# A change to a kernel

A Trainium2 kernel in raw Bass. Each change is traced through the code before it is run; then its result is given, and at the end why.

## The inputs

From the reference program:

~~~python
D_MODEL = 1024
BATCH = 1
SEQ = 512
DEPTH = 1
DEC_BATCH = 8
DEC_SEQ = 1
PAST_LEN = 1024
PAGE_SIZE = 128
MIX_WIDTH = D_MODEL
CONV_CH = MIX_WIDTH // 2
CONV_K = 31
HEAD_DIM = 64
N_HEADS = (MIX_WIDTH - CONV_CH) // HEAD_DIM
N_KV = 2
GQA_R = N_HEADS // N_KV
ROT_DIM = HEAD_DIM // 4
ROPE_THETA = 500000.0
CMP_LEN = 32
CMP_STRIDE = 16
CMP_HIDDEN = 2 * HEAD_DIM
SEL_BLOCK = 64
N_SEL = 16
WINDOW = 512
Q_BLOCK = 64
D_FF = 4 * D_MODEL
N_IN = 2 * CONV_CH + N_HEADS * HEAD_DIM + 6 * N_KV * HEAD_DIM + 3 * N_HEADS
EPS = 1e-6
NEG = -1e30
kernel_name = 'hymba_conformer_nsa_decode_step'
~~~

The reference program's inputs, by name, type and shape:

~~~text
x_prompt: float32 [1, 512, 1024]
x_sample: float32 [8, 1, 1024]
cache_k_cmp: float32 [1, 80, 128, 2, 64]
cache_v_cmp: float32 [1, 80, 128, 2, 64]
cache_k_sel: float32 [1, 80, 128, 2, 64]
cache_v_sel: float32 [1, 80, 128, 2, 64]
cache_k_win: float32 [1, 8, 512, 2, 64]
cache_v_win: float32 [1, 8, 512, 2, 64]
cache_conv: float32 [1, 8, 30, 512]
page_table: int32 [8, 8]
g_pre_mix: float32 [1, 1024]
w_in: float32 [1, 1024, 2328]
conv_w: float32 [1, 31, 512]
conv_b: float32 [1, 512]
conv_ln_g: float32 [1, 512]
conv_ln_b: float32 [1, 512]
cmp_k_w1: float32 [1, 32, 64, 128]
cmp_k_b1: float32 [1, 128]
cmp_k_w2: float32 [1, 128, 64]
cmp_k_pe: float32 [1, 32, 64]
cmp_v_w1: float32 [1, 32, 64, 128]
cmp_v_b1: float32 [1, 128]
cmp_v_w2: float32 [1, 128, 64]
cmp_v_pe: float32 [1, 32, 64]
w_out: float32 [1, 1024, 1024]
g_post_mix: float32 [1, 1024]
g_pre_ffn: float32 [1, 1024]
w_up: float32 [1, 1024, 4096]
w_down: float32 [1, 4096, 1024]
g_post_ffn: float32 [1, 1024]
~~~

## The kernel

This version passes the check below. Parts that the changes do not touch are left out, as marked.

~~~python
from contextlib import ExitStack
import numpy as np
import concourse.bass as bass
from concourse import mybir
F32 = mybir.dt.float32
F32R = mybir.dt.float32r
BF16 = mybir.dt.bfloat16
I32 = mybir.dt.int32
U32 = mybir.dt.uint32
ALU = mybir.AluOpType
ACT = mybir.ActivationFunctionType
AX = mybir.AxisListType
P = 128
D = 1024
KT = D // P
TP = 512
NS = 8
T = TP + NS
HT = T // 2
QT = TP // P
CH = 512
CT = CH // P
TAPS = 31
HD = 64
NH = 8
G = 2
# ... lines 27 to 31 left out
STRIDE = 16
NCH_S = PAST // STRIDE
NCH_P = TP // STRIDE
# ... lines 35 to 41 left out
V_GPRE, V_CB, V_LG, V_LB, V_GPOST, V_GPRE2, V_GPOST2 = 0, 8, 12, 16, 20, 28, 36
V_B1, V_CW, V_PE = 44, 46, 46 + CT * TAPS
N_VEC = V_PE + 32
C_ID, C_PERM, C_COS, C_SIN = 0, 128, 256, 256 + T
# ... lines 46 to 53 left out
C_J = C_OV + 16
C_CI = C_J + 14
C_PAR = C_CI + 2
N_C = C_PAR + 2
ROPE = (1, 0, 1, 0, 1, 0, 1, 1, 1, 1)
TOKSLOT = {0: 0, 1: 1, 2: 2, 4: 3}
# ... lines 60 to 65 left out
TV_SUM, TV_XC = 3, 4
TV_NRM = TV_XC + CT + 1
def hymba_step(nc, A):
    ctx = ExitStack()
    with ctx:
        def psum(name):
            return ctx.enter_context(nc.psum_tensor(name, [P, 2, 512], F32))
        def sem(name):
            return ctx.enter_context(nc.semaphore(name))
# ... lines 75 to 86 left out
        def sb(name, shape, dt=F32):
            return ctx.enter_context(nc.sbuf_tensor(name, shape, dt))
# ... lines 89 to 91 left out
        wL = [sb(f"wL{i}", [P, BW], F32R) for i in range(2)]
        vec = sb("vec", [P, N_VEC])
        ones = sb("ones", [P, 2, P])
# ... lines 95 to 100 stand in the diff
            [("cH", [P, CT, T], F32R), ("cL", [P, CT, T], F32R)],
            [("hcp", [P, 2, P], F32), ("ysm", [P, T], F32), ("ctmp", [P, CT, NS, TAPS], F32)],
# ... lines 103 to 107 left out
        cH, cL, hcp, ysm, ctmp = (a[n] for n in ("cH", "cL", "hcp", "ysm", "ctmp"))
        oH, oL, od = b["oH"], b["oL"], b["od"]
        rks, rkw = ([b[n][:, i, :] for i in range(2)] for n in ("rks", "rkw"))
        actH = [(cH if k < CT else oH)[:, k % CT, :] for k in range(KT)]
        actL = [(cL if k < CT else oL)[:, k % CT, :] for k in range(KT)]
# ... lines 113 to 123 left out
        ffn = [("hH", [P, 16, T], F32R), ("hL", [P, 16, T], F32R), ("fs", [P, KT, T], F32),
               ("r2", [P, T], F32), ("r4", [P, T], F32),
               ("rl0", [P, T], F32), ("rl1", [P, T], F32), ("h20", [P, T], F32), ("h21", [P, T], F32)]
        inproj = [("sg", [P, T], F32), ("zr0", [P, T], F32), ("zr1", [P, T], F32), ("zr2", [P, T], F32),
# ... lines 128 to 135 stand in the diff
                ("rawc0", [P, 2048], F32), ("rawc1", [P, 2048], F32),
                ("hc0", [P, XW], F32), ("hc1", [P, XW], F32)]
        attn = [("KTb0", [P, 1536], F32), ("KTb1", [P, 1536], F32), ("PT", [P, 832], F32), ("PTn", [8, 128], F32),
# ... lines 139 to 147 left out
        tail = [("mixT", [P, KT, T], F32)]
        out = {}
        with ExitStack() as pre:
            for name, shape, dt in base:
                out[name] = pre.enter_context(nc.sbuf_tensor(name, shape, dt))
            with ExitStack() as scope:
                for name, shape, dt in cmp_:
# ... lines 155 to 161 stand in the diff
        for name, shape, dt in ffn:
# ... lines 163 to 171 stand in the diff
        (KTb0, KTb1, PT, PTn, Ss, Sw, Pd, Sc0, pnT, im1, im2, sb0, tj, tg, gB, nw, dsm, Qc, Qpad,
         Pb0, Pb1, Pb2, PTb0, PTb1, Pc0, Pc1, PcT, smc, smx, sms, smr) = (out[n] for n, _, _ in attn)
# ... lines 174 to 177 left out
        def C(c0, n, p0=0, p1=P):
            return cst[p0:p1, c0 - C_PERM:c0 - C_PERM + n]
        PA, PB, PR, PS = psum("PA"), psum("PB"), psum("PR"), psum("PS")
        PZ = [PA, PB]
        s_vec, s_cst, s_x, s_misc, s_wg, s_pt, s_us = (sem(n) for n in (
            "vec_loaded", "const_loaded", "x_loaded", "w2_loaded", "wg_loaded", "pt_loaded", "us_loaded"))
        s_raw = [sem(f"block_loaded{i}") for i in range(2)]
        s_whi, s_split, s_wgs = sem("block_hi"), sem("block_split"), sem("wg_split")
        s_init, s_initd, s_idx = sem("pool_init"), sem("dve_init"), sem("idx_ready")
        s_grp = sem("group_done")
        s_gmm = sem("gates_done")
        s_sq, s_st, s_std, s_rinv = sem("squared"), sem("mean_fed"), sem("std_ready"), sem("rinv_ready")
        s_nt, s_nh, s_nl = sem("norm_tmp"), sem("norm_hi"), sem("norm_lo")
        s_sig, s_u, s_z = sem("sigmoid_ready"), sem("glu_ready"), sem("z_ready")
        s_rot, s_rot2, s_t1, s_rope = sem("rot_done"), sem("rot_used"), sem("cos_done"), sem("roped")
        s_tok, s_tokA, s_tokD, s_kzc = sem("tok_done"), sem("tok_evac_act"), sem("tok_evac_dve"), sem("kz_copied")
        s_gt, s_gtt, s_gtk = sem("gates_sig"), sem("gates_turned"), sem("gates_ready")
        s_out = sem("stores_done")
# ... lines 196 to 202 stand in the diff
        s_kt, s_ktA, s_ktD, s_sc = sem("k_turned"), sem("k_evac_act"), sem("k_evac_dve"), sem("scores_done")
        s_q = sem("q_padded")
        s_dA, s_dV, s_dP = sem("dec_act"), sem("dec_dve"), sem("dec_pe")
        s_dpv = sem("dec_pv")
        s_cS, s_cX, s_cP, s_cT, s_cE = (sem(n) for n in ("pc_scores", "pc_exp", "pc_probs", "pc_turned", "pc_evac"))
        s_cV = sem("pc_dve")
# ... lines 209 to 215 stand in the diff
        s_tv, s_ta, s_tp = sem("tail_dve"), sem("tail_act"), sem("tail_pe")
        s_evt = sem("tile_evacuated")
        s_scaled, s_res = sem("branch_scaled"), sem("residual_added")
        s_r = sem("mlp_scale_step")
        s_h2, s_hh, s_hl = sem("h_squared"), sem("h_hi"), sem("h_lo")
        s_fz = sem("fs_zeroed")
        s_y = sem("y_ready")
# ... lines 223 to 226 left out
        def _(sp):
            sp.dma_start(vec[:, :], A["vecs"]).then_inc(s_vec, 16)
# ... lines 229 to 236 stand in the diff
                sp.dma_start(wraw[slot][:, :], A_wblk[bass.ds(b, 1)].rearrange("o p n -> (o p) n"))\
                    .then_inc(s_raw[slot], 16)
            with sp.Fori(1, 6) as i:
                for s in range(2):
                    sp.wait_ge(s_split, 2 * i + s - 1)
                    load(s, 2 * i + s)
            sp.wait_ge(s_split, SPLITS(10))
            sp.dma_start(wraw[0][:, :], A_wblk[12]).then_inc(s_raw[0], 16)
            for b in (13, 14):
                sp.wait_ge(s_pcm, b - 12)
                sp.dma_start(wraw[b % 2][:, :], A_wblk[b]).then_inc(s_raw[b % 2], 16)
            with sp.Fori(0, (N_BLOCKS - 15) // 2) as i:
                for e in range(2):
                    sp.wait_ge(s_split, 12 + 2 * i + e)
                    load(1 - e, 15 + 2 * i + e)
            for k in range(KT):
                sp.wait_ge(s_y, k + 1)
                sp.dma_start(A["y_fm"][:, k, :], xT[:, k, :]).then_inc(s_out, 16)
            sp.wait_ge(s_out, 16 * (KT + 4))
            sp.wait_ge(s_tokst, 16 * 10)
            sp.wait_ge(s_kcd, 16 * 2)
# ... lines 258 to 269 stand in the diff
            pool.wait_ge(s_init, 6)
            def split(b, s, raw_count, n_split, free_sem=None, free_count=0):
                pool.wait_ge(s_raw[s], raw_count)
                if free_sem is not None:
                    pool.wait_ge(free_sem, free_count)
                pool.tensor_tensor(wH[s][:, :], wraw[s][:, :], zero[:, :].broadcast_to([P, BW]), ALU.add)\
                    .then_inc(s_whi, 1)
                pool.wait_ge(s_whi, n_split)
                pool.tensor_tensor(wL[s][:, :], wraw[s][:, :], wH[s][:, :].bitcast(F32), ALU.subtract)\
                    .then_inc(s_split, 1)
            pools_c = [A["pool_kc"], A["pool_vc"]]
            def gather(u):
                kv, pr = divmod(u, 4)
                if u >= 2:
                    pool.wait_ge(s_xt, 4 * (u - 1))
                pool.indirect_dma_start(rawc[u % 2][:, :], None, pools_c[kv],
                                        bass.IndirectOffsetOnAxis(ap=idx[:, pr:pr + 1], axis=0))\
# ... lines 287 to 294 stand in the diff
            gather(4)
            gather(5)
            gather(6)
            split(2, 0, 32, 3, s_cmm, 4)
            gather(7)
# ... lines 300 to 305 stand in the diff
                    split(2 * i + s, s, 16 * i + 16, 2 * i + s + 1, s_grp, 4 * i + 2 * s - 6)
            pool.wait_ge(s_wg, 16)
            pool.tensor_copy(wgH[:, :], wg[:, :]).then_inc(s_wgs, 1)
            pool.wait_ge(s_wgs, 1)
            pool.tensor_tensor(wgL[:, :], wg[:, :], wgH[:, :].bitcast(F32), ALU.subtract).then_inc(s_wgs, 1)
# ... lines 311 to 325 stand in the diff
                kv, b = divmod(i, NS)
                pool.indirect_dma_start(rks[i % 2][:, :], None, pools_s[kv],
# ... lines 328 to 343 left out
            for k in range(KT):
                pool.wait_ge(s_scaled, k + 1)
                pool.tensor_tensor(xT[:, k, :], xT[:, k, :], mixT[:, k, :], ALU.add).then_inc(s_res, 1)
# ... lines 347 to 350 left out
            for k in range(KT):
                pool.wait_ge(s_scaled, KT + k + 1)
                pool.tensor_tensor(xT[:, k, :], xT[:, k, :], fs[:, k, :], ALU.add).then_inc(s_y, 1)
        @block.scalar
        def _(act):
# ... lines 356 to 364 left out
            def root(norm):
                act.wait_ge(s_st, KT * (norm + 1))
                act.activation(rb[:, :].rearrange("p (a b) -> p a b", a=2), PS[:, :, 0:HT], ACT.Sqrt,
                               bias=epsc[:, :]).then_inc(s_std, 1)
            def x_evac(u, i):
                act.wait_ge(s_xt, 4 * u + i + 1)
                act.activation(XH[u % 2][:, 2 * i:2 * i + 2, 0:256],
                               PR[:, i % 2, :].rearrange("p (j n) -> p j n", j=2), ACT.Copy).then_inc(s_xh, 1)
            def gelu(u):
                kv = u // 4
                act.wait_ge(s_cmm, u + 1)
                act.wait_ge(s_bias, kv + 1)
                if u >= 2:
                    act.wait_ge(s_w2m, u - 1)
                act.activation(hc[u % 2][:, 0:256], PA[:, u % 2, 0:256], ACT.Gelu_apprx_tanh,
                               bias=biasc[:, kv:kv + 1]).then_inc(s_gelu, 1)
            act.wait_ge(s_vec, 32)
            for u in range(8):
# ... lines 383 to 385 left out
                if pr == 0:
                    act.wait_ge(s_pei, 2)
                    act.activation(XH[u % 2][:, :, 256:258], vec[:, V_PE + 16 * kv:V_PE + 16 * kv + 16]
                                   .rearrange("p (a j) -> p j a", a=2), ACT.Copy).then_inc(s_pe, 1)
                for i in range(4):
                    x_evac(u, i)
                if 2 <= u < 6:
                    act.wait_ge(s_x, 16)
                    for k in (2 * u - 4, 2 * u - 3):
                        if k >= 2:
                            act.wait_ge(s_st, k - 1)
                        act.activation(sq[k % 2][:, :], xT[:, k, :], ACT.Square).then_inc(s_sq, 1)
                if u == 6:
                    act.wait_ge(s_init, 6)
# ... lines 400 to 411 stand in the diff
                dst = vtok[:, (c - 3) // 2] if c in (3, 5) else ktok[:, TOKSLOT[c]]
                act.activation(dst[:, 0:QT, :], PS[:, 0, :].rearrange("p (t d) -> p t d", t=QT), ACT.Copy)\
                    .then_inc(s_tokA, 1)
            def store_tok(c):
                act.wait_ge(s_tokA, c + 1)
                act.wait_ge(s_tokD, c + 1)
                src = vtok[:, (c - 3) // 2] if c in (3, 5) else ktok[:, TOKSLOT[c]]
                act.dma_start(A["p_rows"][c].rearrange("(t p) d -> p t d", p=P), src[:, 0:QT, :])\
                    .then_inc(s_kcd if c < 2 else s_tokst, 16)
                dst = A["s_rows"][c] if c < 4 else A["s_win"][c - 4][:, WIN - 1, :]
                act.dma_start(dst, src[0:NS, QT, :]).then_inc(s_tokst, 16)
            def kz_copies(bi, kfi):
                act.wait_ge(s_rope, kfi + 1)
                for g in range(G):
# ... lines 426 to 432 stand in the diff
                        act.wait_ge(s_grp, n + 1)
                        if n >= 2:
# ... lines 435 to 437 left out
                else:
                    z = n - 8
                    act.wait_ge(s_grp, n + 1)
                    if z >= 3:
# ... lines 442 to 451 stand in the diff
                        kz_copies(1, 2)
# ... lines 453 to 459 left out
            act.dma_start(A["pconv"], uP[:, :, TP:TP + TAPS - 1]).then_inc(s_out, 16)
# ... lines 461 to 480 stand in the diff
                if b >= 2:
                    act.wait_ge(s_sc, b - 1)
                act.wait_ge(s_kt, 3 * b + 1)
# ... lines 484 to 504 stand in the diff
            act.wait_ge(s_dV, DV_CMAX)
            act.activation(Sc0[:, 0:63], PB[0:64, 1, 0:63], ACT.Exp, bias=dsm[:, 0:1], accum_out=dsm[:, 1:2])\
# ... lines 507 to 511 left out
            act.activation(Ss[:, 0:PAST + 1], Ss[:, 0:PAST + 1], ACT.Exp, bias=dsm[:, 8:9], accum_out=dsm[:, 9:10])\
# ... lines 513 to 518 stand in the diff
            for g in range(G):
                h = slice(g * HD, (g + 1) * HD)
                act.activation(oH[h, :, TP:T],
                               PS[h, 0, 0:64].rearrange("p (b g r) -> p g r b", b=NS, g=G)[:, g], ACT.Copy)\
                    .then_inc(s_dA, 1)
            for i in range(QT):
# ... lines 525 to 527 left out
                act.activation(PcT[:, :, i * P:(i + 1) * P],
                               PR[:, i % 2, 0:256].rearrange("p (a q) -> p a q", a=2), ACT.Copy).then_inc(s_cE, 1)
            for s in range(N_UNITS + 2):
                if s < N_UNITS:
# ... lines 532 to 535 left out
                    act.activation(Pb[s % 3][:, 0:(i + 1) * P], PZ[s // 2 % 2][:, s % 2, 0:(i + 1) * P], ACT.Exp,
                                   bias=smx[:, s:s + 1], accum_out=sms[:, s:s + 1]).then_inc(s_ex, 1)
# ... lines 538 to 580 left out
        def _(dve):
# ... lines 582 to 592 left out
            for i, X in enumerate((XH[0], XH[1], XL[0], XL[1])):
                ins = dve.memset(X[:, :, 256:XW].bitcast(U32), 0)
# ... lines 595 to 600 left out
            for u in range(8):
                kv, pr = divmod(u, 4)
                if pr == 0:
                    dve.wait_ge(s_pel, 2)
                    dve.wait_ge(s_pe, kv + 1)
                    dve.tensor_tensor(XL[u % 2][:, :, 256:258], vec[:, V_PE + 16 * kv:V_PE + 16 * kv + 16]
                                      .rearrange("p (a j) -> p j a", a=2), XH[u % 2][:, :, 256:258].bitcast(F32),
                                      ALU.subtract).then_inc(s_pec, 1)
                for i in range(4):
                    c = slice(2 * i, 2 * i + 2)
                    dve.wait_ge(s_xh, 4 * u + i + 1)
                    dve.tensor_tensor(XL[u % 2][:, c, 0:256], PR[:, i % 2, :].rearrange("p (j n) -> p j n", j=2),
                                      XH[u % 2][:, c, 0:256].bitcast(F32), ALU.subtract).then_inc(s_xl, 1)
                if pr == 1:
                    dve.wait_ge(s_cmm, u)
                    dve.tensor_tensor(biasc[:, kv:kv + 1], PA[:, (u - 1) % 2, 256:257],
                                      vec[:, V_B1 + kv:V_B1 + kv + 1], ALU.add).then_inc(s_bias, 1)
# ... lines 618 to 621 left out
                if u >= 6:
                    for k in range(4 * (u - 6), 4 * (u - 5)):
                        if k >= 2:
                            dve.wait_ge(s_nl, k - 1)
                        dve.scalar_tensor_tensor(out=sq[k % 2][:, :], in0=xT[:, k, :],
                                                 scalar=vec[:, V_GPRE + k:V_GPRE + k + 1], in1=rb[:, :],
                                                 op0=ALU.mult, op1=ALU.mult).then_inc(s_nt, 1)
                        if k >= 1:
                            norm_lo(k - 1)
# ... lines 631 to 640 stand in the diff
            last = {}
            def conv(t, n):
                for _ in range(n):
                    k = taps_done[t]
                    if k == TAPS:
                        return
                    taps_done[t] += 1
                    w = vec[:, V_CW + t * TAPS + k:V_CW + t * TAPS + k + 1]
                    for hf in range(2):
                        c0 = hf * 256
                        src, dst = uP[:, t, k + c0:k + c0 + 256], yC[:, t, c0:c0 + 256]
                        if k == 0:
                            ins = dve.tensor_scalar(dst, src, w, vec[:, V_CB + t:V_CB + t + 1], ALU.mult, ALU.add)
                        else:
                            dve.wait_ge(s_tap, last[t, hf])
                            ins = dve.scalar_tensor_tensor(out=dst, in0=src, scalar=w, in1=dst, op0=ALU.mult,
                                                           op1=ALU.add)
# ... lines 658 to 663 stand in the diff
                nrope[0] += 1
                dve.wait_ge(s_z, z + 1)
                if j >= 1:
                    dve.wait_ge(s_rope, j)
                dve.tensor_tensor(t1[:, :], zr[z % 3][:, :], C(C_COS, T), ALU.mult).then_inc(s_t1, 1)
                dve.wait_ge(s_rot, j + 1)
                dve.tensor_tensor(t2[:, :].rearrange("p (a b) -> p a b", a=2), PR[:, :, 0:HT],
                                  C(C_SIN, T).rearrange("p (a b) -> p a b", a=2), ALU.mult).then_inc(s_rot2, 1)
                dve.wait_ge(s_t1, j + 1)
                dve.wait_ge(s_rot2, j + 1)
# ... lines 674 to 679 stand in the diff
                dve.tensor_tensor(dst, t1[:, :], t2[:, :], ALU.add).then_inc(s_rope, 1)
# ... lines 681 to 684 left out
            for n in range(N_Z + 2):
                if n < 8:
                    if n % 2 == 1:
# ... lines 688 to 692 left out
                        dve.tensor_tensor(uP[:, t, TAPS - 1 + HT:TAPS - 1 + TP], PB[:, 1, 0:TP - HT], sg[:, HT:TP],
                                          ALU.mult).then_inc(s_u, 1)
# ... lines 695 to 698 left out
                else:
                    z = n - 8
                    if 1 <= z <= 10 and ROPE[z - 1]:
# ... lines 702 to 736 stand in the diff
                dve.tensor_copy(kcBD[h, g * 32:(g + 1) * 32], PS[h, 0, g * 32:(g + 1) * 32]).then_inc(s_w2e, 1)
            dve.wait_ge(s_w2m, 10)
            for rr in range(2):
# ... lines 740 to 750 stand in the diff
                if b >= 2:
                    dve.wait_ge(s_sc, b - 1)
                dve.wait_ge(s_kt, 3 * b + 2)
                dve.tensor_copy(KTb[b % 2][:, 512:1024], PR[:, 1, :]).then_inc(s_ktD, 1)
# ... lines 755 to 758 left out
            for g in range(G):
                h = slice(g * HD, (g + 1) * HD)
                src = qT[h, :, TP:T]
# ... lines 762 to 778 stand in the diff
                nv[0] += 1
# ... lines 780 to 816 left out
            for bi, S_, n_, o, na in ((1, Sw, WIN, 4, 4), (0, Ss, PAST, 8, 5)):
# ... lines 818 to 820 left out
                v(dve.tensor_scalar(S_[:, 0:n_ + 1], S_[:, 0:n_ + 1], dsm[:, o + 3:o + 4], gB[:, 1 + bi:2 + bi],
                                    ALU.mult, ALU.mult))
                v(dve.tensor_scalar(nw[:, bi, :], C(C_BM, 8, 0, 64), S_[:, n_:n_ + 1], None, ALU.mult))
            assert nv[0] == DV_P
# ... lines 825 to 830 stand in the diff
                v(dve.tensor_tensor(oL[h, :, TP:T],
                                    PS[h, 0, 0:64].rearrange("p (b g r) -> p g r b", b=NS, g=G)[:, g],
                                    oH[h, :, TP:T].bitcast(F32), ALU.subtract))
            nc_ = [0]
            def cv(ins):
                ins.then_inc(s_cV, 1)
# ... lines 837 to 943 left out
        def _(pe):
# ... lines 945 to 950 left out
            def group(s, c, pz, src_h, src_l, k0=0, first=True, last=True, nk=KT):
# ... lines 952 to 969 left out
            def turn_unit(u):
                pe.wait_ge(s_rc[u % 2], 16 * (u // 2 + 1))
                raw = rawc[u % 2][:, :].rearrange("p (g n) -> p g n", g=G)
                for i in range(4):
# ... lines 974 to 976 left out
                    for jj in range(2):
                        for g in range(G):
                            jp = 2 * i + jj
                            mm = pe.transpose(PR[:, f % 2, (jj * 2 + g) * P:(jj * 2 + g + 1) * P],
                                              raw[:, g, jp * P:(jp + 1) * P], ident[:, :])
                    mm.then_inc(s_xt, 1)
            def cmp_mm(u):
# ... lines 984 to 992 left out
                for t in range(16):
                    w = slice(t * P, (t + 1) * P)
                    sh = t // 8
                    for i, (W_, X_) in enumerate(((wH, XH), (wH, XL), (wL, XH))):
                        mm = pe.matmul(PA[:, u % 2, 0:N], W_[s][:, w], X_[u % 2][:, t % 8, sh:sh + N],
                                       start=(t == 0 and i == 0), stop=(t == 15 and i == 2))
                mm.then_inc(s_cmm, 1)
# ... lines 1000 to 1006 stand in the diff
                for g in range(G):
                    if u < 4:
                        mm = pe.matmul(PS[g * HD:(g + 1) * HD, u % 2, 0:P], w2[:, 0, :], h[:, g * P:(g + 1) * P],
# ... lines 1010 to 1015 left out
            for u in range(9):
# ... lines 1017 to 1020 left out
                if 2 <= u < 6:
# ... lines 1022 to 1024 left out
                    feed_tile(2 * u - 3, PB)
                if u >= 2:
                    cmp_out(u - 2)
# ... lines 1028 to 1036 stand in the diff
                mm.then_inc(s_rot, 1)
            def turn_tok(c):
                if ROPE[c]:
                    j = sum(ROPE[:c])
                    pe.wait_ge(s_rope, j + 1)
                    src = kf[j % 2]
                else:
                    pe.wait_ge(s_z, c + 1)
                    src = zr[c % 3]
# ... lines 1046 to 1050 left out
                pe.transpose(PS[0:NS, 1, 0:P], src[:, TP:T], ident[:, :]).then_inc(s_tok, 1)
            pe.wait_ge(s_nl, KT)
            for n in range(N_Z):
# ... lines 1054 to 1062 left out
                elif n >= 10:
                    pe.wait_ge(s_z, n - 2 - 8 + 1)
                group(b % 2, c, PZ[n % 2], actH, actL)
                if n == 0:
                    cmp_out(7)
# ... lines 1068 to 1073 stand in the diff
            pe.wait_ge(s_z, 9)
            for hf in range(2):
# ... lines 1076 to 1085 left out
            for t in range(QT):
                pe.transpose(PS[:, 0, t * 24:(t + 1) * 24], gT[:, t * P:(t + 1) * P], ident[0:24, 0:24])
# ... lines 1088 to 1104 stand in the diff
                                   start=(t == 0), stop=(t == 15))
                mm.then_inc(s_pcm, 1)
# ... lines 1107 to 1112 left out
            pe.wait_ge(s_gelu, 10)
            for rr in range(2):
# ... lines 1115 to 1124 stand in the diff
                    if b >= 1:
                        pe.wait_ge(s_ktA if q == 0 else s_ktD, 2 * b - 1 if q == 0 else b)
# ... lines 1127 to 1135 left out
            def key_scores(b):
                pe.wait_ge(s_ktA, 2 * b + 2)
# ... lines 1138 to 1145 stand in the diff
                pe.matmul(PA[0:64, 1, :], q, KTb[b % 2][:, 512:1024], start=f, stop=l)
                pe.matmul(PB[0:64, 0, :], q, KTb[b % 2][:, 1024:1536], start=f, stop=l)
                pe.matmul(PB[0:64, 1, 0:64], q, kcS[:, b * 64:(b + 1) * 64], start=f, stop=l).then_inc(s_sc, 1)
            pe.wait_ge(s_w2e, 14)
# ... lines 1150 to 1162 stand in the diff
            for bi in range(2):
                pe.matmul(PS[0:64, 1, bi * 8:bi * 8 + 8], Qc[:, :], knew[:, bi, :], start=True, stop=True)
            pe.matmul(PS[0:64, 1, 16:40], C(C_EB, 64, 0, 8), gtok[0:8, QT, :], start=True, stop=True).then_inc(s_sc, 1)
            pe.wait_ge(s_dV, DV_PN)
            pe.transpose(PR[0:64, 0, 0:64], Sc0[:, :], ident[0:64, 0:64]).then_inc(s_dP, 1)
            pe.wait_ge(s_dV, DV_PN + 1)
            pe.matmul(PR[0:64, 1, 0:16], pnT[:, :], C(C_OV, 16, 0, 64), start=True, stop=True).then_inc(s_dP, 1)
            pe.wait_ge(s_dV, DV_PN + 2)
            pe.matmul(PR[0:64, 0, 64:80], C(C_RS, 64, 0, 64), im1[:, :], start=True, stop=True).then_inc(s_dP, 1)
# ... lines 1172 to 1182 left out
            for b in range(NS):
# ... lines 1184 to 1192 left out
                pe.matmul(o, PT[:, 768 + b * 8:768 + b * 8 + 8], vcS[:, b // 2, :], start=False, stop=False)
                for bi in range(2):
# ... lines 1195 to 1200 stand in the diff
            mm.then_inc(s_dP, 1)
            def pc_scores(i):
                for r in range(R):
# ... lines 1204 to 1209 stand in the diff
                    pe.wait_ge(s_cE, i - 1)
                for rp in range(2):
                    mm = pe.transpose(PR[:, i % 2, rp * P:(rp + 1) * P], Pc[i % 2][:, rp * P:(rp + 1) * P], ident[:, :])
# ... lines 1213 to 1297 left out
def kernel(**inputs):
# ... lines 1299 to 1360 left out
    consts = np.concatenate(
# ... lines 1362 to 1372 left out
    ins = {"wblk": wblk, "wgate": wgate, "vecs": vecs, "consts": consts, "x_fm": tiles(xs.T), "us0": us0,
# ... lines 1374 to 1382 left out
    for kv in range(2):
        outs[f"s_win{kv}"] = (NS, WIN, P)
    nc = bacc.Bacc("TRN2", target_bir_lowering=False, num_devices=1)
    arrays, A = {}, {}
    for name, v in ins.items():
        v = np.ascontiguousarray(v)
        arrays[name + "_dram"] = v
        A[name] = nc.dram_tensor(name + "_dram", v.shape, mybir.dt.from_np(v.dtype), kind="ExternalInput").ap()
    for name, shape in outs.items():
        A[name] = nc.dram_tensor(name + "_dram", shape, F32, kind="ExternalOutput").ap()
    for base, n in (("p_rows", 6), ("s_rows", 4), ("s_win", 2)):
        A[base] = [A[f"{base}{i}"] for i in range(n)]
# ... lines 1395 to 1406 left out
~~~

## The check

Each version is built for the chip and then run in the instruction-level simulator with its race detector on. The run must end, and the outputs must be finite and agree with the reference within bounds. A version can fail by a data race, a semaphore race, a deadlock, NaN or inf, wrong values, a read of memory that it has not written, or a refusal by the build. The simulator fills memory that was never written with NaN and refuses most reads of bytes that still belong to an earlier tile.

## Change 1, to the kernel above

~~~diff
--- before.py
+++ after.py
@@ -95,6 +95,7 @@
         epsc = sb("epsc", [P, 1])
         zero = sb("zero", [P, 1])
         ident = sb("ident", [P, P])
+        swap = sb("swap", [P, P])
         sq = [sb(f"sq{i}", [P, T]) for i in range(2)]
         rb = sb("rb", [P, T])
         a = region(
@@ -128,8 +129,7 @@
                   ("t1", [P, T], F32), ("t2", [P, T], F32), ("kf0", [P, T], F32), ("kf1", [P, T], F32),
                   ("ktok", [P, 4, QT + 1, P], F32), ("gT", [24, T], F32),
                   ("wg", [P, KT * 24], F32), ("wgH", [P, KT * 24], F32R), ("wgL", [P, KT * 24], F32R),
-                  ("pch0", [NCH_P, 2048], F32)]
-        pcmp = [("pch1", [NCH_P, 2048], F32), ("space_of_z", [P, 32], F32), ("XP", [P, 2, 8, 130], F32)]
+                  ("XP", [P, 2, 8, 130], F32)]
         XW = 260
         cmp_ = [("XH0", [P, KT, XW], F32R), ("XH1", [P, KT, XW], F32R),
                 ("XL0", [P, KT, XW], F32R), ("XL1", [P, KT, XW], F32R),
@@ -155,7 +155,7 @@
                     out[name] = scope.enter_context(nc.sbuf_tensor(name, shape, dt))
             for name, shape, dt in mixer:
                 out[name] = pre.enter_context(nc.sbuf_tensor(name, shape, dt))
-            for group in (inproj, pcmp, attn, tail):
+            for group in (inproj, attn, tail):
                 with ExitStack() as scope:
                     for name, shape, dt in group:
                         out[name] = scope.enter_context(nc.sbuf_tensor(name, shape, dt))
@@ -163,9 +163,8 @@
             out[name] = sb(name, shape, dt)
         (cst, identb, maskb, uS, w2, biasc, kcBD, vcBD, kcS, vcS, pt_i, idx) = (out[n] for n, _, _ in base)
         (uP, yC, qT, kz, knew, vtok, gtok) = (out[n] for n, _, _ in mixer)
-        (sg, zr0, zr1, zr2, t1, t2, kf0, kf1, ktok, gT, wg, wgH, wgL, pch0) = (out[n] for n, _, _ in inproj)
+        (sg, zr0, zr1, zr2, t1, t2, kf0, kf1, ktok, gT, wg, wgH, wgL, XP) = (out[n] for n, _, _ in inproj)
         zr, kf = [zr0, zr1, zr2], [kf0, kf1]
-        pch, XP = [pch0, out["pch1"]], out["XP"]
         XH, XL = [out["XH0"], out["XH1"]], [out["XL0"], out["XL1"]]
         rawc = [out["rawc0"], out["rawc1"]]
         hc = [out["hc0"], out["hc1"]]
@@ -196,7 +195,6 @@
         s_kcd = sem("kcmp_stored")
         s_tap, s_ys = sem("conv_step"), sem("conv_sample")
         s_rc = [sem(f"cmp_raw_loaded{i}") for i in range(2)]
-        s_rp = [sem(f"cmp_prompt_loaded{i}") for i in range(2)]
         s_xt, s_xh, s_xl, s_pe, s_cmm = sem("x_turned"), sem("x_hi"), sem("x_lo"), sem("pe_col"), sem("cmp_unit")
         s_bias, s_gelu, s_w2m, s_w2e = sem("cmp_bias"), sem("gelu_done"), sem("cmp_out"), sem("cmp_out_used")
         s_dec = [sem(f"dec_loaded{i}") for i in range(2)]
@@ -209,7 +207,7 @@
         s_pei, s_pel, s_pec = sem("xh_zeroed"), sem("xl_zeroed"), sem("pe_col_lo")
         s_tokst = sem("tokens_stored")
         s_init2 = sem("mixer_zeroed")
-        s_xpz, s_xp, s_pcm = sem("prompt_x_zeroed"), sem("prompt_x"), sem("prompt_cmp")
+        s_swp, s_xp, s_pcm = sem("prompt_swapped"), sem("prompt_x"), sem("prompt_cmp")
         s_S, s_mx, s_ex, s_pn, s_T, s_ev, s_pv, s_oh, s_ol = (sem(n) for n in (
             "att_scores", "att_max", "att_exp", "att_norm", "att_turned", "att_evac", "att_pv", "att_ohi", "att_olo"))
         s_sm = sem("att_small")
@@ -229,8 +227,13 @@
             sp.dma_start(ident[:, :], A["consts"][:, 0:P]).then_inc(s_vec, 16)
             sp.dma_start(wraw[0][:, :], A_wblk[0]).then_inc(s_raw[0], 16)
             sp.dma_start(w2[:, :, :], A["w2"]).then_inc(s_misc, 16)
+            sp.dma_start(swap[:, 0:64], A["consts"][:, 64:P]).then_inc(s_misc, 16)
+            sp.dma_start(swap[:, 64:P], A["consts"][:, 0:64]).then_inc(s_misc, 16)
+            sp.wait_ge(s_rc[0], 16)
             sp.dma_start(xT[:, :, :], A["x_fm"]).then_inc(s_x, 16)
             sp.dma_start(wraw[1][:, :], A_wblk[1]).then_inc(s_raw[1], 16)
+            sp.dma_start(cst[:, 0:C_CI - C_PERM], A["consts"][:, P:C_CI]).then_inc(s_cst, 16)
+            sp.dma_start(C(C_PAR, 2), A["consts"][:, C_PAR:C_PAR + 2]).then_inc(s_cst, 16)
             sp.dma_start(wg[:, :], A["wgate"]).then_inc(s_wg, 16)
             sp.dma_start(uS[:, :, :, :], A["us0"]).then_inc(s_us, 16)
             def load(slot, b):
@@ -258,12 +261,11 @@
         @block.gpsimd
         def _(pool):
             pool.dma_start(pt_i[:, :], A["pt_rep"]).then_inc(s_pt, 16)
-            pool.dma_start(cst[:, :], A["consts"][:, P:N_C]).then_inc(s_cst, 16)
+            pool.dma_start(C(C_CI, 2), A["consts"][:, C_CI:C_CI + 2]).then_inc(s_pt, 16)
             for t_, v in ((ones[:, 0, :], 1.0 / D), (ones[:, 1, :], 1.0 / CH), (epsc[:, :], EPS),
                           (zero[:, :], 0.0), (kcBD[:, :], 0.0), (vcBD[:, :, :], 0.0)):
                 pool.memset(t_, v).then_inc(s_init, 1)
-            pool.wait_ge(s_pt, 16)
-            pool.wait_ge(s_cst, 16)
+            pool.wait_ge(s_pt, 32)
             pool.tensor_scalar(idx[:, 0:4], pt_i[:, 0:4], 8.0, C(C_CI, 1), ALU.mult, ALU.add).then_inc(s_idx, 1)
             pool.tensor_scalar(idx[:, 4:12], pt_i[:, 4:12], 16.0, C(C_CI + 1, 1), ALU.mult, ALU.add)\
                 .then_inc(s_idx, 1)
@@ -287,8 +289,8 @@
                     .then_inc(s_rc[u % 2], 16)
             pool.wait_ge(s_idx, 2)
             gather(0)
+            split(0, 0, 16, 1)
             gather(1)
-            split(0, 0, 16, 1)
             gather(2)
             gather(3)
             split(1, 1, 16, 2)
@@ -300,6 +302,7 @@
             pool.wait_ge(s_cmm, 8)
             pool.memset(uP[:, :, 0:TAPS - 1], 0.0).then_inc(s_init2, 1)
             split(3, 1, 32, 4, s_cmm, 8)
+            pool.memset(XP[:, :, :, 64:130], 0.0).then_inc(s_init2, 1)
             pool.memset(kz[:, :, :, :], 0.0).then_inc(s_init2, 1)
             with pool.Fori(2, 4) as i:
                 for s in range(2):
@@ -311,15 +314,6 @@
             split(8, 0, 16 * 5, 9, s_grp, 10)
             split(9, 1, 16 * 5, 10, s_grp, 12)
             split(10, 0, 16 * 6, 11, s_grp, 14)
-            def prompt_chunks(kv):
-                rows_ = A["p_rows"][kv].rearrange("(c j) n -> c j n", j=STRIDE)
-                for g in range(G):
-                    pool.dma_start(pch[kv][:, g * 1024:(g + 1) * 1024].rearrange("c (j d) -> c j d", j=STRIDE),
-                                   rows_[:, :, g * HD:(g + 1) * HD]).then_inc(s_rp[kv], 16)
-            pool.wait_ge(s_kcd, 32)
-            prompt_chunks(0)
-            pool.wait_ge(s_rope, 7)
-            prompt_chunks(1)
             pool.wait_ge(s_gmm, 1)
             pools_s, wins = [A["pool_ks"], A["pool_vs"]], [A["win_k"], A["win_v"]]
             def dec_load(i):
@@ -400,12 +394,12 @@
                     act.wait_ge(s_st, KT)
                     act.activation(rb[:, :].rearrange("p (a b) -> p a b", a=2), PB[:, :, 0:HT], ACT.Sqrt,
                                    bias=epsc[:, :]).then_inc(s_std, 1)
-                if u >= 1:
-                    gelu(u - 1)
                 if u >= 6:
                     for k in range(4 * (u - 6), 4 * (u - 5)):
                         act.wait_ge(s_nt, k + 1)
                         act.activation(actH[k], sq[k % 2][:, :], ACT.Copy).then_inc(s_nh, 1)
+                if u >= 1:
+                    gelu(u - 1)
             gelu(7)
             def tok_evac(c):
                 act.wait_ge(s_tok, c + 1)
@@ -426,7 +420,17 @@
                     h = slice(g * HD, (g + 1) * HD)
                     act.activation(kz[h, bi, g, :], kf[kfi % 2][h, 0:TP], ACT.Copy).then_inc(s_kzc, 1)
                 act.activation(knew[:, bi, :], kf[kfi % 2][:, TP:T], ACT.Copy).then_inc(s_kzc, 1)
-            act.wait_ge(s_init2, 2)
+            def prompt_chunks():
+                act.wait_ge(s_rope, 1)
+                act.wait_ge(s_swp, 1)
+                for kv, own in enumerate((kf[0], zr[1])):
+                    for jj in range(2):
+                        h = slice(jj * HD, (jj + 1) * HD)
+                        for g, src in ((jj, own[h, 0:TP]), (1 - jj, PR[h, kv, :])):
+                            act.activation(XP[h, kv, :, g * 32:(g + 1) * 32],
+                                           src.rearrange("p (c t j) -> p t c j", t=8, j=2)[:, :, :, jj], ACT.Copy)\
+                                .then_inc(s_xp, 1)
+            act.wait_ge(s_init2, 3)
             for n in range(N_Z):
                 if n < 8:
                     if n % 2 == 0:
@@ -442,10 +446,14 @@
                         if ROPE[z - 3]:
                             act.wait_ge(s_rot, sum(ROPE[:z - 2]))
                             act.wait_ge(s_t1, sum(ROPE[:z - 2]))
+                        if z == 4:
+                            act.wait_ge(s_xp, 8)
                         if z - 3 < 6 and not ROPE[z - 3]:
                             act.wait_ge(s_tok, z - 2)
                     act.activation(zr[z % 3][:, :].rearrange("p (a b) -> p a b", a=2), PZ[n % 2][:, :, 0:HT],
                                    ACT.Copy, scale=(HD ** -0.5 if z >= 6 else 1.0)).then_inc(s_z, 1)
+                    if z == 2:
+                        prompt_chunks()
                     if z == 4:
                         kz_copies(0, 1)
                     if z == 6:
@@ -461,20 +469,10 @@
             act.dma_start(A["sconv"], uS[:, :, :, 1:TAPS]).then_inc(s_out, 16)
             for kv in range(2):
                 act.dma_start(A["s_win"][kv][:, 0:WIN - 1, :], A["win_rows"][kv][:, 1:WIN, :]).then_inc(s_out, 16)
-            act.wait_ge(s_xpz, 1)
-            for kv in range(2):
-                act.wait_ge(s_xt, 32 + kv + 1)
-                act.activation(XP[:, kv, :, 0:64], PR[:, kv, :].rearrange("p (j n) -> p j n", j=8), ACT.Copy)\
-                    .then_inc(s_xp, 1)
             for kv in range(2):
                 act.wait_ge(s_pcm, kv + 1)
                 act.activation(hcp[:, kv, 0:64], PA[:, kv, 0:64], ACT.Gelu_apprx_tanh, bias=biasc[:, kv:kv + 1])\
                     .then_inc(s_gelu, 1)
-            for t in range(CT):
-                act.wait_ge(s_tv, TV_XC + t)
-                if t >= 2:
-                    act.wait_ge(s_tp, t)
-                act.activation(sq[t % 2][:, :], yC[:, t, :], ACT.Square).then_inc(s_ta, 1)
             act.wait_ge(s_tokst, 16 * 10)
             act.wait_ge(s_kcd, 32)
             def keys_evac(b):
@@ -484,21 +482,8 @@
                 act.activation(KTb[b % 2][:, 0:512], PR[:, 0, :], ACT.Copy).then_inc(s_ktA, 1)
                 act.wait_ge(s_kt, 3 * b + 3)
                 act.activation(KTb[b % 2][:, 1024:1536], PS[:, 0, :], ACT.Copy).then_inc(s_ktA, 1)
-            keys_evac(0)
-            act.wait_ge(s_tp, 1 + CT)
-            act.activation(rb[:, :].rearrange("p (a b) -> p a b", a=2), PA[:, :, 0:HT], ACT.Sqrt, bias=epsc[:, :])\
-                .then_inc(s_ta, 1)
-            for b in range(1, NS):
+            for b in range(NS):
                 keys_evac(b)
-                t = b - 1
-                if t < CT:
-                    act.wait_ge(s_tv, TV_NRM + t)
-                    if t >= 2:
-                        act.wait_ge(s_tv, TV_NRM + CT + t - 2)
-                    act.activation(sq[t % 2][:, :], yC[:, t, :], ACT.Silu, scale=vec[:, V_LG + t:V_LG + t + 1],
-                                   bias=vec[:, V_LB + t:V_LB + t + 1]).then_inc(s_ta, 1)
-                    act.wait_ge(s_ta, CT + 2 + 2 * t)
-                    act.activation(actH[t], sq[t % 2][:, :], ACT.Copy).then_inc(s_ta, 1)
             act.wait_ge(s_sc, NS + 1)
             act.activation(Ss[:, 0:PAST].rearrange("p (a b) -> p a b", a=2), PA[0:64, :, :], ACT.Copy).then_inc(s_dA, 1)
             act.activation(Sw[:, 0:WIN], PB[0:64, 0, :], ACT.Copy).then_inc(s_dA, 1)
@@ -513,6 +498,22 @@
                 .then_inc(s_dA, 1)
             act.wait_ge(s_dP, DP_PT)
             act.activation(PT[:, 0:512], PR[:, 0, :], ACT.Copy).then_inc(s_dA, 1)
+            for t in range(CT):
+                act.wait_ge(s_tv, TV_XC + t)
+                if t >= 2:
+                    act.wait_ge(s_tp, t)
+                act.activation(sq[t % 2][:, :], yC[:, t, :], ACT.Square).then_inc(s_ta, 1)
+            act.wait_ge(s_tp, 1 + CT)
+            act.activation(rb[:, :].rearrange("p (a b) -> p a b", a=2), PB[:, :, 0:HT], ACT.Sqrt, bias=epsc[:, :])\
+                .then_inc(s_ta, 1)
+            for t in range(CT):
+                act.wait_ge(s_tv, TV_NRM + t)
+                if t >= 2:
+                    act.wait_ge(s_tv, TV_NRM + CT + t - 2)
+                act.activation(sq[t % 2][:, :], yC[:, t, :], ACT.Silu, scale=vec[:, V_LG + t:V_LG + t + 1],
+                               bias=vec[:, V_LB + t:V_LB + t + 1]).then_inc(s_ta, 1)
+                act.wait_ge(s_ta, CT + 2 + 2 * t)
+                act.activation(actH[t], sq[t % 2][:, :], ACT.Copy).then_inc(s_ta, 1)
             act.wait_ge(s_dpv, NS)
             act.activation(od[:, :].rearrange("p (a b) -> p a b", a=2), PA[0:8, :, :], ACT.Copy).then_inc(s_dA, 1)
             act.wait_ge(s_dP, DP_OT)
@@ -631,10 +632,10 @@
             norm_lo(KT - 1)
             cmp_out_evac(6)
             cmp_out_evac(7)
-            dve.wait_ge(s_cst, 16)
+            dve.wait_ge(s_cst, 32)
             dve.tensor_copy(identb[:, :], ident[:, :]).then_inc(s_initd, 1)
             dve.tensor_copy(maskb[:, :], C(C_MASK, P)).then_inc(s_initd, 1)
-            dve.wait_ge(s_init2, 2)
+            dve.wait_ge(s_init2, 3)
             dve.wait_ge(s_us, 16)
             taps_done = [0] * CT
             steps = [0]
@@ -658,6 +659,11 @@
                         ins.then_inc(s_tap, 1)
                         steps[0] += 1
                         last[t, hf] = steps[0]
+            def conv_some(n):
+                for _ in range(n):
+                    left = [t for t in range(CT) if taps_done[t] < TAPS]
+                    if left:
+                        conv(left[0], 1)
             nrope = [0]
             def rope(z):
                 j = nrope[0]
@@ -674,6 +680,7 @@
                 if j < 3:
                     if j == 2:
                         dve.wait_ge(s_tok, 1)
+                        dve.wait_ge(s_xp, 8)
                     dst = kf[j % 2][:, :]
                 else:
                     dst = qT[:, j - 3, :]
@@ -702,35 +709,12 @@
                         rope(z - 1)
                     if 2 <= z < 8:
                         tok_evac_s(z - 2)
-                    conv(z // 3 if z < 9 else 3, 6)
+                    if z < 9:
+                        conv(z // 3, 5)
             dve.wait_ge(s_gtt, 1)
             dve.tensor_copy(gtok[:, 0:QT, :], PS[:, 0, 0:96].rearrange("p (t j) -> p t j", t=QT)).then_inc(s_gtk, 1)
             dve.tensor_copy(gtok[0:NS, QT, :], PS[0:NS, 0, 96:120]).then_inc(s_gtk, 1)
             dve.wait_ge(s_rope, 7)
-            dve.wait_ge(s_kzc, 6)
-            dve.memset(XP[:, :, :, 64:130], 0.0).then_inc(s_xpz, 1)
-            for t in range(CT):
-                conv(t, TAPS)
-            for t in range(CT):
-                w = vec[:, V_CW + t * TAPS:V_CW + (t + 1) * TAPS].unsqueeze(1).broadcast_to([P, NS, TAPS])
-                dve.tensor_tensor(ctmp[:, t], uS[:, t, :, :], w, ALU.mult).then_inc(s_ys, 1)
-            dve.wait_ge(s_ys, CT)
-            dve.tensor_reduce(yC[:, :, TP:T], ctmp[:, :, :, :], AX.X, ALU.add).then_inc(s_ys, 1)
-            dve.wait_ge(s_ys, CT + 1)
-            dve.tensor_tensor(yC[:, :, TP:T], yC[:, :, TP:T],
-                              vec[:, V_CB:V_CB + CT].unsqueeze(2).broadcast_to([P, CT, NS]), ALU.add).then_inc(s_ys, 1)
-            tv = [0]
-            def tvi(ins, wait=True):
-                ins.then_inc(s_tv, 1)
-                tv[0] += 1
-                if wait:
-                    dve.wait_ge(s_tv, tv[0])
-            dve.wait_ge(s_tap, 2 * TAPS * CT)
-            dve.wait_ge(s_ys, CT + 2)
-            tvi(dve.tensor_tensor(ysm[:, :], yC[:, 0, :], yC[:, 1, :], ALU.add))
-            tvi(dve.tensor_tensor(ysm[:, :], ysm[:, :], yC[:, 2, :], ALU.add))
-            tvi(dve.tensor_tensor(ysm[:, :], ysm[:, :], yC[:, 3, :], ALU.add))
-            assert tv[0] == TV_SUM
             dve.wait_ge(s_w2m, 9)
             for g in range(G):
                 h = slice(g * HD, (g + 1) * HD)
@@ -740,11 +724,6 @@
                 for g in range(G):
                     h = slice(rr * 64 + g * 32, rr * 64 + (g + 1) * 32)
                     dve.tensor_copy(vcBD[h, rr, g * HD:(g + 1) * HD], PS[h, 1, 0:HD]).then_inc(s_w2e, 1)
-            dve.wait_ge(s_tp, 1)
-            for t in range(CT):
-                y3 = yC[:, t, :].rearrange("p (a b) -> p a b", a=2)
-                tvi(dve.tensor_tensor(y3, y3, PB[:, :, 0:HT], ALU.subtract), wait=False)
-            assert tv[0] == TV_XC - 1 + CT
             dve.wait_ge(s_tokst, 16 * 10)
             dve.wait_ge(s_kcd, 32)
             def keys_evac(b):
@@ -762,17 +741,9 @@
                 dve.tensor_copy(Qc[h, :].rearrange("p (b g r) -> p g r b", b=NS, g=G)[:, g], src).then_inc(s_q, 1)
                 dve.tensor_copy(Qpad[h, :].rearrange("p (b s) -> p s b", b=NS)[:, g * R:(g + 1) * R, :], src)\
                     .then_inc(s_q, 1)
-            dve.wait_ge(s_ta, CT + 1)
-            tvi(dve.reciprocal(rb[:, :], rb[:, :]))
-            for t in range(CT):
-                tvi(dve.tensor_tensor(yC[:, t, :], yC[:, t, :], rb[:, :], ALU.mult), wait=False)
-            assert tv[0] == TV_NRM - 1 + CT
             for b in range(1, NS):
                 keys_evac(b)
-                t = b - 2
-                if 0 <= t < CT:
-                    dve.wait_ge(s_ta, CT + 1 + 2 * (t + 1))
-                    tvi(dve.tensor_tensor(actL[t], sq[t % 2][:, :], actH[t].bitcast(F32), ALU.subtract), wait=False)
+                conv_some(4)
             nv = [0]
             def v(ins):
                 ins.then_inc(s_dV, 1)
@@ -825,6 +796,40 @@
             dve.wait_ge(s_dP, DP_PT)
             v(dve.tensor_copy(PT[:, 512:832], PR[:, 1, 0:320]))
             v(dve.tensor_copy(PTn[:, :], PS[0:8, 0, 0:128]))
+            conv_some(TAPS * CT)
+            for t in range(CT):
+                w = vec[:, V_CW + t * TAPS:V_CW + (t + 1) * TAPS].unsqueeze(1).broadcast_to([P, NS, TAPS])
+                dve.tensor_tensor(ctmp[:, t], uS[:, t, :, :], w, ALU.mult).then_inc(s_ys, 1)
+            dve.wait_ge(s_ys, CT)
+            dve.tensor_reduce(yC[:, :, TP:T], ctmp[:, :, :, :], AX.X, ALU.add).then_inc(s_ys, 1)
+            dve.wait_ge(s_ys, CT + 1)
+            dve.tensor_tensor(yC[:, :, TP:T], yC[:, :, TP:T],
+                              vec[:, V_CB:V_CB + CT].unsqueeze(2).broadcast_to([P, CT, NS]), ALU.add).then_inc(s_ys, 1)
+            tv = [0]
+            def tvi(ins, wait=True):
+                ins.then_inc(s_tv, 1)
+                tv[0] += 1
+                if wait:
+                    dve.wait_ge(s_tv, tv[0])
+            dve.wait_ge(s_tap, 2 * TAPS * CT)
+            dve.wait_ge(s_ys, CT + 2)
+            tvi(dve.tensor_tensor(ysm[:, :], yC[:, 0, :], yC[:, 1, :], ALU.add))
+            tvi(dve.tensor_tensor(ysm[:, :], ysm[:, :], yC[:, 2, :], ALU.add))
+            tvi(dve.tensor_tensor(ysm[:, :], ysm[:, :], yC[:, 3, :], ALU.add))
+            assert tv[0] == TV_SUM
+            dve.wait_ge(s_tp, 1)
+            for t in range(CT):
+                y3 = yC[:, t, :].rearrange("p (a b) -> p a b", a=2)
+                tvi(dve.tensor_tensor(y3, y3, PB[:, :, 0:HT], ALU.subtract), wait=False)
+            assert tv[0] == TV_XC - 1 + CT
+            dve.wait_ge(s_ta, CT + 1)
+            tvi(dve.reciprocal(rb[:, :], rb[:, :]))
+            for t in range(CT):
+                tvi(dve.tensor_tensor(yC[:, t, :], yC[:, t, :], rb[:, :], ALU.mult), wait=False)
+            assert tv[0] == TV_NRM - 1 + CT
+            for t in range(CT):
+                dve.wait_ge(s_ta, CT + 1 + 2 * (t + 1))
+                tvi(dve.tensor_tensor(actL[t], sq[t % 2][:, :], actH[t].bitcast(F32), ALU.subtract), wait=False)
             dve.wait_ge(s_dA, 9)
             for g in range(G):
                 h = slice(g * HD, (g + 1) * HD)
@@ -1000,7 +1005,7 @@
             def cmp_out(u):
                 pe.wait_ge(s_gelu, u + 1)
                 if u == 0:
-                    pe.wait_ge(s_misc, 16)
+                    pe.wait_ge(s_misc, 48)
                 if u >= 2:
                     pe.wait_ge(s_w2e, u - 1)
                 h = hc[u % 2]
@@ -1028,9 +1033,11 @@
             def rot(z, j):
                 pe.wait_ge(s_z, z + 1)
                 if j == 0:
-                    pe.wait_ge(s_cst, 16)
+                    pe.wait_ge(s_cst, 32)
                 else:
                     pe.wait_ge(s_rot2, j)
+                if j == 1:
+                    pe.wait_ge(s_xp, 8)
                 for hf in range(2):
                     mm = pe.matmul(PR[:, hf, 0:HT], C(C_PERM, P), zr[z % 3][:, hf * HT:(hf + 1) * HT],
                                    start=True, stop=True)
@@ -1068,6 +1075,11 @@
                 z = n - 8
                 if z >= 1 and ROPE[z - 1]:
                     rot(z - 1, sum(ROPE[:z - 1]))
+                if z == 2:
+                    pe.wait_ge(s_rope, 1)
+                    for kv, src in enumerate((kf[0], zr[1])):
+                        mm = pe.matmul(PR[:, kv, :], swap[:, :], src[:, 0:TP], start=True, stop=True)
+                    mm.then_inc(s_swp, 1)
                 if 2 <= z < 8:
                     turn_tok(z - 2)
             pe.wait_ge(s_wgs, 2)
@@ -1088,17 +1100,9 @@
             pe.transpose(PS[0:NS, 0, 96:120], gT[:, TP:T], ident[0:24, 0:24]).then_inc(s_gtt, 1)
             pe.wait_ge(s_rope, 7)
             for kv in range(2):
-                pe.wait_ge(s_rp[kv], 32)
-                pw = pch[kv][:, :].rearrange("p (g n) -> p g n", g=G)
-                for jp in range(8):
-                    for g in range(G):
-                        mm = pe.transpose(PR[:, kv, (jp * 2 + g) * 32:(jp * 2 + g + 1) * 32],
-                                          pw[:, g, jp * P:(jp + 1) * P], ident[0:NCH_P, 0:NCH_P])
-                mm.then_inc(s_xt, 1)
-            for kv in range(2):
                 s = (B_PK + kv) % 2
                 pe.wait_ge(s_raw[s], 16 * ((B_PK + kv) // 2 + 1))
-                pe.wait_ge(s_xp, kv + 1)
+                pe.wait_ge(s_xp, 8)
                 for t in range(16):
                     sh = t // 8
                     mm = pe.matmul(PA[:, kv, 0:P], wraw[s][:, t * P:(t + 1) * P], XP[:, kv, t % 8, sh:sh + P],
@@ -1115,10 +1119,6 @@
                 mm = pe.matmul(PS[rr * 64:(rr + 1) * 64, 1, 0:HD], hcp[:, 1, 0:64], w2[:, 1, :],
                                start=True, stop=True)
             mm.then_inc(s_w2m, 1)
-            pe.wait_ge(s_tv, TV_SUM)
-            for hf in range(2):
-                mm = pe.matmul(PB[:, hf, 0:HT], ones[:, 1, :], ysm[:, hf * HT:(hf + 1) * HT], start=True, stop=True)
-            mm.then_inc(s_tp, 1)
             def turn_keys(b):
                 pe.wait_ge(s_dec[b % 2], 32 * (b // 2 + 1))
                 for q in range(2):
@@ -1138,8 +1138,6 @@
                 pe.wait_ge(s_ktD, b + 1)
                 if b == 0:
                     pe.wait_ge(s_q, 6)
-                    pe.wait_ge(s_tv, TV_XC - 1 + CT)
-                    pe.wait_ge(s_ta, CT + 1)
                 q = Qpad[:, b * 64:(b + 1) * 64]
                 f, l = b == 0, b == NS - 1
                 pe.matmul(PA[0:64, 0, :], q, KTb[b % 2][:, 0:512], start=f, stop=l)
@@ -1150,13 +1148,6 @@
             for b in range(NS + 1):
                 if b < NS:
                     turn_keys(b)
-                if b == 0:
-                    for t in range(CT):
-                        pe.wait_ge(s_ta, t + 1)
-                        for hf in range(2):
-                            mm = pe.matmul(PA[:, hf, 0:HT], ones[:, 1, :], sq[t % 2][:, hf * HT:(hf + 1) * HT],
-                                           start=(t == 0), stop=(t == CT - 1))
-                        mm.then_inc(s_tp, 1)
                 if b >= 1:
                     key_scores(b - 1)
             pe.wait_ge(s_kzc, 6)
@@ -1195,6 +1186,20 @@
                     mm = pe.matmul(o, PTn[0:8, bi * 64 + b * 8:bi * 64 + b * 8 + 8], vtok[0:8, bi, QT, :],
                                    start=False, stop=(bi == 1))
                 mm.then_inc(s_dpv, 1)
+                if b == 3:
+                    pe.wait_ge(s_tv, TV_SUM)
+                    for hf in range(2):
+                        mm = pe.matmul(PB[:, hf, 0:HT], ones[:, 1, :], ysm[:, hf * HT:(hf + 1) * HT],
+                                       start=True, stop=True)
+                    mm.then_inc(s_tp, 1)
+                if b == 5:
+                    pe.wait_ge(s_tv, TV_XC - 1 + CT)
+                    for t in range(CT):
+                        pe.wait_ge(s_ta, t + 1)
+                        for hf in range(2):
+                            mm = pe.matmul(PB[:, hf, 0:HT], ones[:, 1, :], sq[t % 2][:, hf * HT:(hf + 1) * HT],
+                                           start=(t == 0), stop=(t == CT - 1))
+                        mm.then_inc(s_tp, 1)
             pe.wait_ge(s_dA, 7)
             for b in range(NS):
                 mm = pe.transpose(PS[:, 0, b * 8:(b + 1) * 8], od[:, b * P:(b + 1) * P], ident[0:8, 0:8])
@@ -1204,6 +1209,7 @@
                     mm = pe.matmul(PZ[i // 2][:, i % 2, r * 64:(r + 1) * 64], qT[:, r, i * P:(i + 1) * P], kcBD[:, :],
                                    start=True, stop=True)
                 mm.then_inc(s_cS, 1)
+            pe.wait_ge(s_ta, CT + 1)
             def pc_turn(i):
                 pe.wait_ge(s_cV, 9 * i + 9)
                 if i >= 2:
~~~

### Trace

**Step 1. Hunks in order.**
- New SBUF tile `swap` [P,P]. `pch0`, `pch1` and the `pcmp` scope go; `XP` moves into `inproj`.
- Semaphores: `s_rp` and `s_xpz` go, `s_swp` is new.
- sp: two `swap` loads on `s_misc`, a wait on `s_rc[0]`, and `cst` in two loads on `s_cst`.
- pool: `C(C_CI, 2)` loaded on `s_pt`; `split(0…)` goes before `gather(1)`; memset of `XP` on `s_init2`; `prompt_chunks` removed.
- act: `gelu(u - 1)` after the norm copies; new `prompt_chunks` reading `kf[0]`, `zr[1]`, `PR` and writing `XP` on `s_xp`; conv LayerNorm moved later, its sqrt now from `PB`.
- dve: counts for `s_cst` and `s_init2`, `conv_some`, an `s_xp` wait in `rope`, LayerNorm moved.
- pe: swap matmuls into `PR` at z = 2, prompt transposes removed, LayerNorm matmuls into `PB` at b = 3 and b = 5.

**Step 2. Start-up loads.** Do the split loads cover `cst`? They write columns P to C_CI and C_PAR to C_PAR+2, and pool writes C_CI and C_CI+1. N_C is C_PAR+2, so the row is full. `pool.wait_ge(s_pt, 32)` demands both pool loads in full; dve and pe demand `s_cst` 32, both sp loads. `swap` and `w2` share `s_misc`, and `pe.wait_ge(s_misc, 48)` is the total of three loads, so no partial mix satisfies it.

**Step 3. Does `sp.wait_ge(s_rc[0], 16)` hang or race?** gather(0) needs `s_idx` 2, which needs `s_pt` 32 and the memsets, none from sp. gather(2), the next to raise `s_rc[0]`, waits `s_xt` 4, which PE raises only after its own `s_rc[0]` wait of 16. So only gather(0) can meet the wait. split(0) needs `s_raw[0]` 16, and that load is issued before the sp wait. Both close.

**Step 4. Does moving `gelu` lock ACT?** At u = 6 ACT waits `s_nt` 1 to 4 before gelu(5). DVE's norm at u = 6 follows the four XL subtractions, fed by ACT's x_evac earlier in that trip. The DVE lines 618 to 621 are left out; the trailing `cmp_out_evac(6)` and `(7)` suggest that trip u handles u - 2, needing gelu(4), done in trip 5. The printed lines show no cycle.

**Step 5. `XP` placement.** Sizes with visible shapes put `XP` after `gT` and `wg*`, where `pch0` (8192 bytes) stood; `XP` is 2·8·130·4 = 8320, a growth of 128 bytes in that scope. `swap` adds 512. The attention tiles overlay it later: DVE waits `s_w2m` 9 and ACT waits `s_pcm` 2, both after PE has read `XP`. Its pad 64:130 is zeroed by pool, and `act.wait_ge(s_init2, 3)` precedes the ACT fill, with PE waiting `s_xp` 8. These close.

**Step 6. The swap matmuls.** PE adds in the z loop:
`if z == 2: pe.wait_ge(s_rope, 1)`, then matmuls with `src` = `kf[0]` and `zr[1]`.
Who writes each? `kf[0]` is the output of rope(0), and `s_rope` 1 covers it. `zr[1]` is written by ACT for z = 1: `act.activation(zr[z % 3]…).then_inc(s_z, 1)`, the second increment of `s_z`. So the read requires `s_z` at least 2.

Trace of PE's `s_z` waits:
- n = 8 (z = 0): group into PA. No rot.
- n = 9 (z = 1): group into PB; then rot(0, 0), waiting `s_z` 1.
- n = 10 (z = 2): the branch `elif n >= 10: pe.wait_ge(s_z, n - 2 - 8 + 1)` gives 10 - 9 = 1. The group runs. `ROPE[1]` is 0, so rot(1) is not called. Then `s_rope` 1, then the read of `zr[1]`.
- n = 11: the same branch waits `s_z` 2, one trip too late. `turn_tok(1)`, which waits `s_z` 2, is also at z = 3.

**Step 7. Could `s_rope` 1 carry `s_z` 2?** rope(0) on DVE waits `dve.wait_ge(s_z, z + 1)` with z = 0, so 1, then `s_rot` 1, `s_t1` 1, `s_rot2` 1. `s_rot` 1 is PE's rot(0), which needs `s_z` 1. None depends on ACT's z = 1 copy. That copy waits `s_grp` 10 and can still be running while DVE and PE go on.

Could the weight blocks carry it? Taking two groups per block, as the split counts suggest, the splits wait `s_grp`, `4 * i + 2 * s - 6`, a PE count with no ACT in it. The body of `group` is left out, but it is generic over n, and its caller supplies the `s_z` waits. The branch n ≥ 10 is printed in full, so no hidden sibling branch applies at n = 10. Lines 1068 onward stand in the diff.

In time, group 10 has 8 K-tiles of several matmuls, so ACT usually finishes before PE arrives. But nothing orders the two: if ACT is late, PE reads `zr[1]` partly written. The Trainium skill's overview says engines run in parallel and synchronize only through semaphores, so duration is no ordering. A race detector over semaphores sees ACT's write and PE's read of `zr[1]` as unordered.

**Step 8. ACT's own read of `zr[1]`.** prompt_chunks runs after z = 2 and waits `s_rope` 1 and `s_swp` 1, then reads `zr[1][h, 0:TP]`, written two copies earlier on ACT. Neither wait carries `s_z` 2, as step 7 found. Elsewhere ACT waits on its own counter before rereading (`act.wait_ge(s_ta, CT + 2 + 2 * t)`). The skill's page on ScalarE does not state that an ACT read follows an ACT write in queue order alone. This is a second sign of the same missing edge.

**Step 9. Remaining places.** `PR` after swap: rot j = 1 waits `s_xp` 8 before overwriting. `zr[1]` at z = 4: `act.wait_ge(s_xp, 8)` precedes overwriting. `kf[0]` at j = 2: DVE waits `s_xp` 8. No cycle: PE reaches swap after group 10, and ACT's z = 2 copy needs only `s_grp` 11.

LayerNorm: `PB` after the decode copies is free by b = 3, since PE has waited on `s_dV` counts that follow the score evacuation; `pe.wait_ge(s_ta, CT + 1)` guards `PB` against pc_scores. `ysm` and `ctmp` overlay `cH`, and ACT writes `actH` only after `TV_NRM`, behind `s_tp` 1. `conv_some` keeps each `s_tap` wait and finishes all taps before the `2 * TAPS * CT` wait. These close as far as printed.

**Step 10. Weighing.** The values and build look sound, and no deadlock was found. The fault is the unordered pair on `zr[1]`: ACT's z = 1 copy against PE's swap matmul at n = 10, where only `s_z` 1 and `s_rope` 1 are held. It exists on every schedule as a missing edge, though the data may often be right. The forecast is a data race reported on `zr1`.

Verdict before the run: it fails with a data race (chance of passing: 10 in 100).

### Result

The version failed with a data race.

~~~text
RaceCondition: Single-core race (core 0)
READ(zr1) without proper synchronization with prior op WRITE(zr1) which is Activation instruction #65, but this READ is only synchronized with Activation instructions through #64.
Prior Instruction I-600 : ACT Activation wait:S[group_done]>=10 out=[dt.float32@zr1_set:[[520, 128], [1, 520]]] in=[dt.float32@PB_set:[[1024, 128], [512, 2], [1, 260]], 0, 1, 0] func=ActivationFunctionType.Copy  update:S[z_ready]++1
Current Instruction I-4329 :  PE Matmult out=[dt.float32@PR_set+512:[[1024, 128], [1, 512]]] in=[dt.float32@zr1_set:[[520, 128], [1, 512]], dt.float32@swap_set:[[128, 128], [1, 128]]] start_tensor_calc=True stop_tensor_calc=True tile_size=(128, 128) tile_position=(0, 0)  update:S[prompt_swapped]++1
~~~

## Trying a fix

Steps 6 and 7 found this fault. Activation instruction #65 is the z = 1 copy into `zr1`, behind `group_done` 10; the READ is the `PR_set+512` swap matmul, ordered only through #64. PE needs `s_z` 2 there; `s_swp` then carries it to ACT's read in step 8.

~~~diff
--- before.py
+++ after.py
@@ -1078,4 +1078,5 @@
                 if z == 2:
                     pe.wait_ge(s_rope, 1)
+                    pe.wait_ge(s_z, 2)
                     for kv, src in enumerate((kf[0], zr[1])):
                         mm = pe.matmul(PR[:, kv, :], swap[:, :], src[:, 0:TP], start=True, stop=True)
~~~

ACT's z = 1 copy raises `s_z` to 2 and needs only `s_grp` 10, which PE raised at n = 9, so the new wait closes no cycle. `prompt_chunks` waits `s_swp` 1 and inherits the edge before it reads `zr[1]`. No count or space changes. The remaining risk is a later fault that this race hid, in the moved LayerNorm or the early `XP` fill; the printed waits there appear complete. Chance of passing: 82 in 100.

The patched version passed the check.

The check passed, so the added `pe.wait_ge(s_z, 2)` cures the fault: PE's read of `zr[1]` now follows the ACT copy that writes it. The run also accepts ACT's own read in `prompt_chunks`, reached through `s_swp`. It gives up the overlap of the first swap matmul, on `kf[0]`, with that copy. The printed lines show no other place to mend. The patched version was not run on a chip.

## Why change 1 failed

A wait orders a read only after the increments that its count reaches and what those increments carry with them, so where another engine writes an operand, that write must be covered by some wait, direct or through a chain. Here `s_z` 1 and `s_rope` 1 cover `kf[0]`, and nothing covers `zr[1]`. The rule comes from the message, and the Trainium skill's architecture overview agrees: engines run in parallel and synchronize only through semaphores. A chip could therefore read a partly written `zr[1]`; this was not run on a chip. Before the change `turn_tok(1)` read that tile behind `s_z` 2.

The trace in hindsight. The forecast was right, and for the right cause. Step 6 decided it, by recounting the n = 10 wait as 1 against the 2 that `zr[1]` needs; step 7 then showed that rope(0) carries no more.

One inference in step 7 does not hold as given: the printed `elif n >= 10` follows an arm in the left-out lines 1054 to 1062, so the printed code alone does not exclude an earlier arm at n = 10. Its conclusion is right, since the message has PE synchronized only through ACT #64.

Step 8 named ACT's own reread as a second sign of the missing edge. In the patched version PE's wait reaches ACT through `s_swp`, and the check accepts that read with no further line. Whether it would have been reported without that edge was not run.

Steps 4, 5 and 9 lean in part on left-out lines, for the `cmp_out_evac` order, the overlays and the `PB` evacuation, and step 7's two groups per block is a guess. The patched version keeps all those places, and the check raises no objection there.

To carry over. When a change makes one engine read two buffers written by different instructions, trace for each buffer which increment marks its write and confirm that a wait before the read reaches that count, directly or through another engine that has already waited for it; a wait covering one operand need not cover the other.
